# A change to a kernel

A Trainium2 kernel in raw Bass. Each change is traced through the code before it is run; then its result is given, and at the end why.

## The inputs

From the reference program:

~~~python
D_MODEL = 1024
BATCH = 1
SEQ = 512
DEPTH = 2
DEC_BATCH = 1
DEC_SEQ = 32
PAST_LEN = 256
CHUNK = 64
HEAD_DIM = 64
H_A = 8
H_B = 4
H_C = 16
D_A = H_A * HEAD_DIM
D_B = H_B * 2 * HEAD_DIM
D_C = H_C * HEAD_DIM
IN_AB = 3 * D_A + 3 * D_B
IN_C = 3 * D_C + H_C
A_LEFT_CHUNKS = 8
A_PAST = A_LEFT_CHUNKS * CHUNK
A_BAND = A_PAST + CHUNK
REL_CLIP = 128
D_FF = 2816
N_SUB = 3
MACARON_W = 0.5
Q_BLOCK = 128
EPS = 1e-6
NEG_INF = -1e30
FORGET_BIAS_INIT = 3.0
ATTN_SCALE = HEAD_DIM ** -0.5
kernel_name = 'hybrid_chunk_stream_encoder_step'
_drawn_inputs = setup_inputs
def setup_inputs(seed: int = 0) -> dict:
    key = jax.random.key(seed)
    ks = jax.random.split(key, 32)
    n_even = (DEPTH + 1) // 2
    n_odd = DEPTH // 2
    a_win = min(A_PAST, PAST_LEN)
    def nrm(k, shape, s):
        return jax.random.normal(k, shape, jnp.float32) * s
    return {
        'x_prompt': nrm(ks[0], (BATCH, SEQ, D_MODEL), 1.0),
        'x_sample': nrm(ks[1], (DEC_BATCH, DEC_SEQ, D_MODEL), 1.0),
        'c_prompt': nrm(ks[2], (BATCH, D_MODEL), 1.0),
        'c_sample': nrm(ks[3], (DEC_BATCH, D_MODEL), 1.0),
        'cache_a_k': nrm(ks[4], (n_even, DEC_BATCH, a_win, H_A, HEAD_DIM), 1.0),
        'cache_a_v': nrm(ks[5], (n_even, DEC_BATCH, a_win, H_A, HEAD_DIM), 1.0),
        'cache_b_k': nrm(ks[6], (n_even, DEC_BATCH, PAST_LEN, H_B, 2 * HEAD_DIM), 1.0),
        'cache_b_v': nrm(ks[7], (n_even, DEC_BATCH, PAST_LEN, H_B, 2 * HEAD_DIM), 1.0),
        'cache_c_k': nrm(ks[8], (n_odd, DEC_BATCH, PAST_LEN, H_C, HEAD_DIM), 1.0),
        'cache_c_v': nrm(ks[9], (n_odd, DEC_BATCH, PAST_LEN, H_C, HEAD_DIM), 1.0),
        'cache_c_logf': jax.nn.log_sigmoid(FORGET_BIAS_INIT + nrm(ks[10], (n_odd, DEC_BATCH, PAST_LEN, H_C), 1.0)),
        'w_ada': nrm(ks[11], (DEPTH, D_MODEL, 3 * N_SUB * D_MODEL), 0.1 * D_MODEL ** -0.5),
        'b_ada': nrm(ks[12], (DEPTH, 3 * N_SUB * D_MODEL), 0.02),
        'norm_pre': 1.0 + nrm(ks[13], (DEPTH, N_SUB, D_MODEL), 0.05),
        'norm_post': 1.0 + nrm(ks[14], (DEPTH, N_SUB, D_MODEL), 0.05),
        'ffn_w_gate': nrm(ks[15], (DEPTH, 2, D_MODEL, D_FF), D_MODEL ** -0.5),
        'ffn_w_up': nrm(ks[16], (DEPTH, 2, D_MODEL, D_FF), D_MODEL ** -0.5),
        'ffn_w_down': nrm(ks[17], (DEPTH, 2, D_FF, D_MODEL), D_FF ** -0.5),
        'w_in_ab': nrm(ks[18], (n_even, D_MODEL, IN_AB), D_MODEL ** -0.5),
        'w_out_ab': nrm(ks[19], (n_even, D_A + D_B, D_MODEL), (D_A + D_B) ** -0.5),
        'relpos_a': nrm(ks[20], (n_even, H_A, 2 * REL_CLIP + 1), 0.2),
        'lambda_b': nrm(ks[21], (n_even, 4, HEAD_DIM), 0.1),
        'subln_b': 1.0 + nrm(ks[22], (n_even, 2 * HEAD_DIM), 0.05),
        'w_in_c': nrm(ks[23], (n_odd, D_MODEL, IN_C), D_MODEL ** -0.5),
        'b_f': FORGET_BIAS_INIT + nrm(ks[24], (n_odd, H_C), 0.5),
        'w_out_c': nrm(ks[25], (n_odd, D_C, D_MODEL), D_C ** -0.5),
    }
def setup_inputs(seed=0):
    import zlib
    import numpy as np
    out = dict(_drawn_inputs(seed))
    spreads = {}
    factors = {'relpos_a': 2.927}
    for name, (base, spread) in spreads.items():
        noise = np.random.default_rng([zlib.crc32(name.encode()), seed]).standard_normal(out[name].shape)
        drawn = base * np.exp(spread * noise) if base else spread * noise
        out[name] = __import__('jax').numpy.asarray(drawn.astype(out[name].dtype))
    for name, factor in factors.items():
        out[name] = (out[name] * factor).astype(out[name].dtype)
    return out
~~~

## The kernel

This version passes the check below. Parts that the changes do not touch are left out, as marked.

~~~python
from contextlib import ExitStack
import numpy as np
import concourse.bass as bass
from concourse import mybir
F32 = mybir.dt.float32
F32R = mybir.dt.float32r
I32 = mybir.dt.int32
ALU = mybir.AluOpType
ACT = mybir.ActivationFunctionType
AX = mybir.AxisListType
P = 128
DM = 1024
KT = DM // P
SEQ, DEC, PAST = 512, 32, 256
TOK = SEQ + DEC
# ... lines 16 to 19 left out
QT = SEQ // P
D_FF = 2816
FT = D_FF // P
HD = 64
# ... lines 24 to 28 left out
PSLOTS = 4
NRAW, NREG = 4, 3
KIND = ["ffn", "ab", "ffn", "ffn", "c", "ffn"]
# ... lines 32 to 46 left out
POOL_X = [(6, 7)] * 6
APART = {"ffn": (7,), "ab": (6, 7), "c": (6, 7)}
NORM_V = [(0, 1)] * 5 + [(0, 1, 2, 3)]
FL_DECAY = 15
# ... lines 51 to 57 stand in the diff
           5: {}}
DN_JOBS = {0: {4 * i: 12 + i for i in range(4)}, 2: {5 * i: 22 + i for i in range(3)},
           3: {5 * i: 33 + i for i in range(3)}, 5: {}}
SEVEN = {5: range(5, FT)}
# ... lines 62 to 66 left out
def by_seven(j, f):
    return f in SEVEN.get(j, ())
# ... lines 69 to 87 left out
class Plan:
    def __init__(self):
        self.units = {}
        self.order = []
# ... lines 92 to 99 left out
    def load(self, name, tiles, split=True, hl=None, behind=None):
        slot = len(self.order) % NRAW
# ... lines 102 to 107 left out
        elif split:
# ... lines 109 to 143 left out
        both = [(("d", j, m, c), (0, 1)) for m in range(6) for c in range(3)] + [(("d", j, 6, 0), (0, 1))]
        late = [("d", j, 6, 1), ("d", j, 6, 2), ("d", j, 7, 0), ("d", j, 7, 1), ("d", j, 7, 2)]
    else:
        both = [(("o", j, m), (0, 1)) for m in range(2)]
        late = [("o", j, m) for m in range(2, KT)]
    return both, [(u, (0,)) for u in late], [(u, (1,)) for u in late]
# ... lines 150 to 234 left out
def program(nc, ins, outs):
# ... lines 236 to 269 left out
    with ExitStack() as ctx:
        def sem(name):
            return ctx.enter_context(nc.semaphore(name))
        cursor = [((nc.sbuf_base + 63) // 64) * 64]
        def sb_at(name, shape, dt, offset):
            return nc.alloc_sbuf_tensor_at(name, shape, dt, offset=offset)
        def size(shape):
            return int(np.prod(shape[1:])) * 4
        def sb(name, shape, dt=F32):
            t = sb_at(name, shape, dt, cursor[0])
            cursor[0] += (size(shape) + 31) // 32 * 32
            return t
# ... lines 282 to 286 left out
        h_hi = sb("h_hi", [P, KT, TOK], F32R)
        lo_at = cursor[0]
        h_lo = sb("h_lo", [P, KT, TOK], F32R)
        y = sb_at("y", [P, KT, TOK], F32, h_at)
# ... lines 291 to 297 stand in the diff
        mean_c = sb("mean_c", [P, 2, GT])
        acc_at = cursor[0]
        acc = sb("acc", [P, 2, JOB])
        rstd = sb_at("rstd", [P, 2, HALF], F32, acc_at)
        root = sb_at("root", [P, 2, 2, GT], F32, acc_at + size([1, 2, HALF]))
        q_c = sb_at("q_c", [P, 2, GT], F32, acc_at + size([1, 2, HALF]) + size([1, 2, 2, GT]))
        assert size([1, 2, HALF]) + size([1, 6, GT]) <= size([1, 2, JOB])
        ident = sb("ident", [P, P])
# ... lines 306 to 321 left out
        row_inv = sb("row_inv", [P, 10])
# ... lines 323 to 334 left out
        def slots(kind, n, at, cols=P):
            for i in range(n):
                hl = sb_at(f"{kind}_slot{i}", [P, 2, KT, cols], F32R, at + i * size([1, 2, KT, cols]))
# ... lines 338 to 342 left out
        for i in range(2):
            hl = sb_at(f"v_slot{i}", [P, 2, KT // 2, P], F32R, sums_at + i * size([1, 2, KT // 2, P]))
# ... lines 345 to 362 left out
        act_f = sb_at("act_f", [P, FT, TOK], F32, union + size([1, FT, TOK]))
        t_hi, t_lo, t_f = ({j: {} for j in SEVEN} for _ in range(3))
        for held, tiles in ((True, (6, 10, 14, 18)), (False, (14, 18, FT + 14, FT + 18))):
            for k, tile in enumerate(tiles):
                at = union + size([1, tile, TOK])
                hi = sb_at(f"t_hi{tile}_{held}", [P, 4, HALF], F32R, at)
                lo = sb_at(f"t_lo{tile}_{held}", [P, 4, HALF], F32R, at + size([1, 2, TOK]))
                whole = sb_at(f"t_f{tile}_{held}", [P, 4, HALF], F32, at + size([1, 2, TOK]))
# ... lines 371 to 373 left out
        slot_hi["b", 1], slot_lo["b", 1] = (sb_at(f"b_slot{t}", [P, KT, P], F32R, union + size([1, t, TOK]))
                                            for t in (12, FT + 12))
        x_nat = sb_at("x_nat", [P, QT + 1, DM], F32, union)
        rows_at = union + size([1, QT + 1, DM])
        c_rows = sb_at("c_rows", [16, P], F32, rows_at)
        norm_rows = sb_at("norm_rows", [96, P], F32, rows_at + 512)
        ada_rows = sb_at("ada_rows", [72, 2, P], F32, rows_at + 1024)
        lam_in = sb_at("lam_in", [P, 4, HD], F32, rows_at + 2048)
        rel_in = sb_at("rel_in", [8, 257], F32, rows_at + 3072)
        rel_rev = sb_at("rel_rev", [8, 384], F32, rows_at + 3072 + 1056)
        start_at = rows_at + 3072 + 1056 + 1536
        start_w = sb_at("start_w", [P, JOB_U * len(START), 2, JOB], F32, start_at)
        silu_at = start_at + size([1, JOB_U * len(START), 2, JOB])
        silu_pad = sb_at("silu_pad", [P, P + 32 * KT], F32, silu_at)
        silu_first = silu_pad[:, 0:P]
        silu_w = silu_pad[:, P:].rearrange("p (k c) -> p k c", c=32)
        sel4 = sb_at("sel4", [P, 2], F32, silu_at + size([1, P + 32 * KT]))
        assert silu_at + size([1, P + 32 * KT + 2]) <= end
        cursor[0] = union
        o_hi = sb("o_hi", [P, KT, TOK], F32R)
        o_lo = sb("o_lo", [P, KT, TOK], F32R)
# ... lines 395 to 398 left out
        v_nat = sb("v_nat", [P, 2, QT + 1, P])
        ck_nat = sb("ck_nat", [P, 2, 2, P])
        cv_nat = sb("cv_nat", [P, 2, 2, P])
# ... lines 402 to 409 stand in the diff
        b_nat = sb("b_nat", [P, 4, QT + 1, P])
        assert cursor[0] <= nc.sbuf_usable_end, (cursor[0], end)
        dist_i = sb_at("dist_i", [P, SEQ], I32, mixer_top + 8 * 1024 + 2048)
# ... lines 413 to 420 left out
        z_t = sb_at("z_t", [16, TOK], F32, mixer_top)
        e_t = sb_at("e_t", [16, TOK], F32, mixer_top + 2176)
        u_t = sb_at("u_t", [16, TOK], F32, mixer_top + 2 * 2176)
        l_t = sb_at("l_t", [16, TOK], F32, mixer_top + 3 * 2176)
        ones16 = sb_at("ones16", [16, TOK], F32, mixer_top + 4 * 2176)
# ... lines 426 to 428 left out
        ps_o = ctx.enter_context(nc.psum_tensor("ps_o", [P, 512], F32))
        def pair(a):
# ... lines 431 to 443 left out
        def start_bank(i):
            return (ps_o, lin[:, 1, :], lin[:, 2, :], lin[:, 3, :])[i]
# ... lines 446 to 449 left out
        def job_bank(n):
            return (ps_o, ps_t)[JOB_POS[n] % 2]
# ... lines 452 to 522 left out
        exp_done = sem("exp_done")
        inv_done = sem("inv_done")
        comb_half = sem("comb_half")
        comb_done = sem("comb_done")
# ... lines 527 to 534 stand in the diff
        b_std = sem("b_std")
        b_inv = sem("b_inv")
        b_scaled = sem("b_scaled")
        rel_done = sem("rel_done")
# ... lines 539 to 559 left out
        def mixer_counts(kind):
            c = [dict(s=0, tr=0, pv=0, ot=0, inv=0, comb=0) for _ in range(10)]
            for st in range(9):
                n = dict(c[st])
                k = who(kind, st - 1)
                if st >= 1:
                    n["s"] += 10
                    n["tr"] += 5 if k == "b" else 10
                    n["pv"] += 5
                    n["ot"] += 0 if k == "b" else 5
                    n["inv"] += 0 if k == "b" else 5
                    n["comb"] += 5 if k == "b" else 0
# ... lines 572 to 578 left out
        off = {"ab": dict(s=0, tr=0, pv=0, ot=0, inv=0, comb=0, ev=0), "c": dict(counts["ab"][9])}
        off["c"]["ev"] = 27
        off["c"]["ot"] += 8
        class Stage:
            def __init__(self, kind, st):
# ... lines 584 to 591 left out
                self.order = [(t, hh) for t in (3, 2, 1, 0, QT) for hh in (0, 1)]
            def at(self, key):
                return off[self.kind][key] + counts[self.kind][self.st][key]
            def ev(self):
                return off[self.kind]["ev"] + (3 + 3 * self.st if self.st else 3)
            def tile_of(self, p_off):
                p = self.st + p_off
                return p // 2 if self.kind == "ab" else p
# ... lines 600 to 611 left out
        def split_next(half_split, st, s):
            if st.new is not None and s >= 0 and s % 4 < 2 and s < 10:
                k = s // 4 + 1 + ahead(st)
# ... lines 615 to 617 left out
        def ahead(st):
            return st.kind == "c" and st.st == 1
        def lin_steps(st, s):
            if ahead(st):
                return {0: range(6), 1: (6,), 2: (7,), 4: (8,), 6: (9,), 8: (10,), 10: (11,)}.get(s, ())
            return (s,) if s < LIN_STEPS - 1 else ()
# ... lines 624 to 636 stand in the diff
                if st.att is not None and 0 <= j < 10 and (st.att != "b" or j % 2):
                    found.append((s, "probs"))
                if st.new is not None and s in TURN_STEPS[st.att]:
                    found.append((TURN_STEPS[st.att].index(s), "turn"))
            return found
        def turn_bank(st, i):
            return ps_o if st.st == 0 and i == 1 else ps_t
# ... lines 644 to 646 left out
        def first_bank(n):
            return (lin[:, 0, :], lin[:, 2, :], ps_t, ps_o)[n]
        def turn_to(n):
            return (lin[:, 1, :], ps_s[:, 1, :], lin[:, 0, :], lin[:, 2, :], ps_t, ps_o,
# ... lines 651 to 656 left out
        def late_tokens(buf, base, t):
            flat = buf[:].rearrange("p a b n -> p (a b n)") if len(buf.shape) == 4 else buf[:].rearrange("p a n -> p (a n)")
            c = base + t * P - HALF
            return flat[:, c:c + rows(t)]
# ... lines 661 to 665 left out
        def keys(t):
            return (t + 1) * P if t < QT else PAST + DEC
        def rows(t):
            return P if t < QT else DEC
        def score_bank(j, t):
            at = keys(1) if t == 0 else 0
            return ps_s[0:rows(t), j % 2, at:at + keys(t)]
# ... lines 673 to 688 left out
        def adds(j, a, m):
            before = sum(2 * (KT - 1 - len(APART[k])) for k in KIND[:j])
            order = item_order(KIND[j])
            return before + sum(0 < q < APART[KIND[j]][0] for q, _ in order[:order.index((m, a)) + 1])
        def slot_before(j, a, m):
            order = item_order(KIND[j])
# ... lines 695 to 723 left out
        def _(sp):
# ... lines 725 to 764 left out
            for j, kind in enumerate(KIND):
                if kind == "ffn":
                    for f in range(FT):
# ... lines 768 to 772 left out
                        if j == 0 and f == 3:
                            sp.wait_ge(rel_dram, 32)
                            sp.dma_start(rel_scratch[:, :, :], rel_rows.rearrange("h (o n) -> h o n", o=1)
                                         .broadcast_to([8, P, 384])).then_inc(rel_spread, 16)
# ... lines 777 to 814 left out
        def _(pool):
            nc.gpsimd.memset(silu_pad[:], 0.0).then_inc(silu_zero, 1)
            pool.dma_start(bf_col[:], b_f.rearrange("a h -> h a")).then_inc(bf_in, 16)
            nc.gpsimd.memset(ident[:], 0.0).then_inc(pool_const, 1)
# ... lines 819 to 830 left out
            pool.dma_start(lam_in[:].rearrange("p a d -> p (a d)"),
                           lambda_b[0].rearrange("(o a) d -> o (a d)", o=1).broadcast_to([P, 4 * HD])).then_inc(lam_landed, 16)
            pool.dma_start(sub_g[:], subln_b[0:1, :].broadcast_to([P, P])).then_inc(lam_landed, 16)
            pool.dma_start(rel_in[:], relpos[0]).then_inc(rel_dram, 16)
            def cross(j, m, a):
# ... lines 836 to 838 left out
                if m == 0:
                    nc.gpsimd.tensor_tensor(total, xs, ys, ALU.mult).then_inc(xy_added, 1)
# ... lines 841 to 902 left out
            def kv(st):
                if st.st < 8:
                    n = who(st.kind, st.st)
                    pool.wait_ge(pv_done, st.at("pv"))
                    settle(pool)
                    pool.dma_start(ck_nat[:, st.new], cache_in[n][0][st.tile_of(0)]).then_inc(cache_k[st.new], 16)
                    pool.dma_start(cv_nat[:, st.new], cache_in[n][1][st.tile_of(0)]).then_inc(cache_v[st.new], 16)
# ... lines 910 to 926 left out
                    for src, (dp, ds) in zip((k_nat, v_nat), kv_out[n]):
                        pool.dma_start(dp[st.tile_of(0)], src[:, st.new, 0:QT, :]).then_inc(kv_stored[st.new], 16)
                        pool.dma_start(ds[st.tile_of(0)], src[0:DEC, st.new, QT, :]).then_inc(kv_stored[st.new], 16)
# ... lines 930 to 952 left out
        def _(pe):
# ... lines 954 to 1226 left out
            nc.tensor.transpose(ps_s[:, 0, 0:16], c_rows[:], ident[0:16, 0:16])
            nc.tensor.transpose(ps_s[:, 0, 16:112], norm_rows[:], ident[0:96, 0:96]).then_inc(const_tr, 1)
            nc.tensor.transpose(ps_s[:, 1, 0:72], ada_rows[:, 0, :], ident[0:72, 0:72])
            nc.tensor.transpose(ps_s[:, 1, 72:144], ada_rows[:, 1, :], ident[0:72, 0:72]).then_inc(const_tr, 1)
            for _ in range(WARM):
                nc.tensor.transpose(ps_t[:, 0:P], ident[:], ident[:])
            pe.wait_ge(x_in, 32)
            for m in range(KT):
# ... lines 1235 to 1238 left out
                for t in range(QT):
                    nc.tensor.transpose(lin[:, 2 * (m % 2), t * P:(t + 1) * P], x_nat[:, t, m * P:(m + 1) * P], ident[:])
                nc.tensor.transpose(lin[:, 2 * (m % 2) + 1, 0:DEC], x_nat[0:DEC, QT, m * P:(m + 1) * P],
                                    ident[0:DEC, 0:DEC]).then_inc(xt_ps, 1)
                for _ in range(WARM_X):
                    nc.tensor.transpose(ps_t[:, 0:P], ident[:], ident[:])
# ... lines 1245 to 1263 left out
            def turn_forget():
                pe.wait_ge(fl_done, FL_DECAY)
                for t in range(QT + 1):
                    m = nc.tensor.transpose(ps_s[0:rows(t), 0, 16 * t:16 * t + 16],
                                            logf[:, t * P:t * P + rows(t)], ident[0:16, 0:16])
                m.then_inc(fl_ps, 1)
                for t in range(QT + 1):
                    t0 = t * P if t < QT else SEQ + PAST
                    m = nc.tensor.transpose(ps_s[0:rows(t), 1, 16 * t:16 * t + 16],
                                            decay[:, t0:t0 + rows(t)], ident[0:16, 0:16])
                m.then_inc(fl_ps, 1)
            def stage(st):
# ... lines 1276 to 1282 stand in the diff
                    out = (0, 1, 0)[k]
                    if part == 0 and part_half == 0:
                        pe.wait_ge(lo_done, u["idx"] + 1)
                        pe.wait_ge(kv_evac, evs + (0, 0 if st.st == 1 else -1, 1)[k])
# ... lines 1287 to 1296 left out
                def turn(i):
# ... lines 1298 to 1303 left out
                    elif i == 1:
# ... lines 1305 to 1309 left out
                    if i < 2:
                        for t in range(QT):
                            m = nc.tensor.transpose(turn_bank(st, i)[:, t * P:(t + 1) * P], src[:, t * P:(t + 1) * P],
                                                    ident[:])
                    else:
                        pe.wait_ge(cache_k[new], 16 * (st.same_new + 1))
                        nc.tensor.transpose(ps_t[0:DEC, 0:P], kT[:, new, SEQ:TOK], ident[:])
                        nc.tensor.transpose(ps_t[0:DEC, P:2 * P], vT[:, SEQ:TOK], ident[:])
                        for c in range(2):
                            m = nc.tensor.transpose(ps_t[:, (2 + c) * P:(3 + c) * P], ck_nat[:, new, c, :], ident[:])
# ... lines 1320 to 1322 left out
                def scores(j):
                    t, hh = order[j]
                    par, r = st.par, rows(order[j][0])
                    hs = slice(HD * hh, HD * hh + HD)
                    q0 = t * P if t < QT else SEQ
                    if j == 0:
                        if ahead(st):
# ... lines 1330 to 1339 left out
                    if t < QT:
                        m = nc.tensor.matmul(score_bank(j, t), lhs, kT[hs, par, 0:keys(t)],
# ... lines 1342 to 1347 left out
                    m.then_inc(s_ps, 1)
                def transpose_probs(j, q):
                    t = order[j][0]
                    slot = (j - 1 if att == "b" else j) % PSLOTS
# ... lines 1352 to 1358 stand in the diff
                    if t < QT:
                        for b in range(t + 1):
                            m = nc.tensor.transpose(ps_t[:, b * P:(b + 1) * P], probs[:, slot, b * P:(b + 1) * P], ident[:])
                    else:
                        for b in range(2):
                            nc.tensor.transpose(ps_t[:, b * P:b * P + DEC], probs[0:DEC, slot, b * P:(b + 1) * P],
                                                ident[0:DEC, 0:DEC])
                        m = nc.tensor.transpose(ps_t[0:DEC, 2 * P:2 * P + DEC], probs[0:DEC, slot, PAST:PAST + DEC],
                                                ident[0:DEC, 0:DEC])
                    m.then_inc(tr_ps, 1)
                def values(j, q):
                    t, hh = order[j]
# ... lines 1371 to 1377 stand in the diff
                    n = t + 1 if t < QT else 3
                    for b in range(n):
                        if t < QT:
                            lhs, rhs = probsT[:, q % 2, b, :], v_nat[:, par, b, :]
                        elif b < 2:
                            lhs, rhs = probsT[:, q % 2, b, 0:DEC], cv_nat[:, par, b, :]
                        else:
# ... lines 1385 to 1401 stand in the diff
                    blocks = t + 1 if t < QT else 3
                    for b in range(blocks):
                        for hh in (0, 1):
                            hs = slice(HD * hh, HD * hh + HD)
                            if t < QT:
                                lhs, rhs = v_nat[:, par, b, hs], probsT[:, hh, b, :]
                            elif b < 2:
# ... lines 1409 to 1411 left out
                            m = nc.tensor.matmul(ps_o[hs, c], lhs, rhs, start=b == 0, stop=b == blocks - 1)
                    m.then_inc(pv_done, 1)
                def turn_normed(hd, out, out_dec):
# ... lines 1415 to 1417 left out
                    else:
                        pe.wait_ge(o_lo_done, 20 + 2 * hd)
                    for t in range(QT):
                        m = nc.tensor.transpose(out[:, t * P:(t + 1) * P], b_nat[:, hd, t, :], ident[:])
                    m.then_inc(ot_ps, 1)
                    nc.tensor.transpose(out_dec, b_nat[0:DEC, hd, QT, :], ident[0:DEC, 0:DEC]).then_inc(ot_ps, 1)
                if st.st == 0:
                    head(st.j, st.kind)
                    if st.kind == "c":
                        pe.wait_ge(var_done, 2 * st.j + 2)
                        pe.wait_ge(fl_in, 16)
                        for t in range(2):
                            m = nc.tensor.transpose(ps_s[0:16, 0, t * P:(t + 1) * P], clf_nat[:, t, :], ident[:])
# ... lines 1431 to 1434 left out
                for s in range(STEPS + 2):
                    if st.new is not None:
                        for n in lin_steps(st, s):
                            if ahead(st) and n == 0:
                                pe.wait_ge(fl_done, 2)
                            if ahead(st) and n == 4:
# ... lines 1441 to 1443 left out
                    if st.st == 8:
                        for m, k in OUT_PART[st.kind].get(s, ()):
                            if k == 0:
                                pe.wait_ge(kv_evac, evs)
                            if k == OUT_LAST[st.kind]:
                                pe.wait_ge(o_lo_done, st.at("ot"))
                            if k > OUT_LAST[st.kind]:
                                pe.wait_ge(o_lo_done, st.at("ot") + 2 * (k - OUT_LAST[st.kind]))
                            out_part(st.j, m, k)
                    j = s - lag
# ... lines 1454 to 1456 left out
                        for part_half in last_halves(st, s):
                            lin_chunk(LIN_STEPS - 1, part_half)
                    j = s - lag - 1
# ... lines 1460 to 1466 stand in the diff
                            scores(s + i)
                    if st.new is not None and s in TURN_STEPS[att]:
                        turn(TURN_STEPS[att].index(s))
# ... lines 1470 to 1473 left out
            for j, kind in enumerate(KIND):
# ... lines 1475 to 1480 left out
                else:
                    stages(stage, kind)
                    pe.wait_ge(o_lo_done, off["c"]["ot"] if kind == "ab" else off["c"]["ot"] + 40)
# ... lines 1484 to 1486 left out
            for n, (src, a, t) in enumerate(nat_turns):
                if n == 0:
                    pe.wait_ge(y_done, last_before(last, 6, 1) + 1)
                elif n == 1:
                    pe.wait_ge(y_norm_v, y_norms(last, 0, KT - 1)[1])
                elif n < 10:
# ... lines 1493 to 1499 left out
                for k in range(4):
                    m = nc.tensor.transpose(turn_to(n)[0:rows(t), k * P:(k + 1) * P],
                                            (x if src == "x" else y)[:, 4 * a + k, t * P:t * P + rows(t)], ident[:])
                m.then_inc(nat_ps, 1)
        @block.scalar
        def _(act):
            def split(name):
# ... lines 1507 to 1516 left out
                nc.scalar.activation(w_all(dst, u["tiles"]), src, ACT.Copy).then_inc(hi_done, 1)
# ... lines 1518 to 1525 left out
            def take(j, m, a):
                n = last_before(j, m, a)
                i = n - 2 * KT * j
                act.wait_ge(unit_done, ws.count[item_unit(j, m), a])
                src = bank(2 * (m % 2) + a)
                gated = j + 1 < NSUB
                if m % JB == 0:
                    act.wait_ge(job_coef, JOB_POS[6 * j + 4 + m // JB] + 1)
                if m == 0:
                    act.wait_ge(mean_done, 2 + 2 * j)
                    dst = sums[:, a, 0:2, :]
                else:
                    q, b = slot_before(j, a, m)
                    if q in APART[KIND[j]]:
                        act.wait_ge(mean_done, 2 + 2 * j + b + 1)
                    elif q > 0:
                        act.wait_ge(sq_added, adds(j, b, q))
                    dst = square_slot(i)
                k = nc.scalar.activation(dst[:, 0, :], src, ACT.Square)
                cols = [(g, c, slice(c.start - a * HALF, c.stop - a * HALF)) for g, c in groups(a)]
                if gated:
                    for g, _, h in cols:
                        k = nc.scalar.activation(dst[:, 1, h], src[:, h], ACT.Square, scale=co_gate[:, gate_at(j), m, g:g + 1])
                k.then_inc(sq_done, 1)
                for g, c, h in cols:
                    k = nc.scalar.activation(y[:, m, c], src[:, h], ACT.Identity,
                                             scale=co_gate[:, gate_at(j), m, g:g + 1], bias=zero[:, 0:1])
                k.then_inc(y_done, 1)
# ... lines 1554 to 1564 left out
            def rstd_out(j, a):
                act.wait_ge(spread_done, rstd_at(j, a, 1))
                nc.scalar.activation(rstd[:, a, :], root_bank(j, a, 1), ACT.Copy).then_inc(rstd_done, 1)
# ... lines 1568 to 1599 left out
            def late_high(j, f):
# ... lines 1601 to 1603 left out
                nc.scalar.activation(act_hi[:, f, :], act_f[:, f, :], ACT.Copy).then_inc(act_hi_done, 1)
            def seven_item(j, f, i):
# ... lines 1606 to 1609 left out
                def keep(part, src, dst):
                    act.wait_ge(unit_done, ws.count[(part, j, f), 1])
                    nc.scalar.activation(kept(j, dst), src, ACT.Copy).then_inc(part_copied, 1)
# ... lines 1613 to 1790 left out
            def project_mixer(j, kind):
                act.wait_ge(s_ps, off["c"]["s"] * (1 if kind == "ab" else 2))
                act.wait_ge(pv_done, off["c"]["pv"] + (40 if kind == "c" else 0))
# ... lines 1794 to 1821 left out
            for m in range(KT):
                if m in X_ACT:
                    act.wait_ge(xt_ps, m + 1)
                    nc.scalar.activation(x[:, m, :], turned_x0(m), ACT.Copy).then_inc(x_copied_a, 1)
# ... lines 1826 to 1830 left out
                nc.scalar.activation(sums[:, :, 0, :] if m == 0 else two(work[:, m % 2, :]), two(src),
                                     ACT.Square).then_inc(x_squared, 1)
            def rows_of(i):
                act.wait_ge(rows_ps, i + 1)
                nc.scalar.activation(start_rows(i), start_bank(i)[:, :], ACT.Copy).then_inc(rows_out, 1)
# ... lines 1836 to 1868 left out
            def stage(st):
                order, att = st.order, st.att
                plan_t = tr_plan(st)
                def evac(k, a=None):
# ... lines 1873 to 1875 left out
                    src = pair((0, 1, 0)[k]) if a is None else bank((0, 2, 3)[k])
                    nc.scalar.activation(two(dst) if a is None else dst[:, half(a)], src, ACT.Copy,
                                         scale=HD ** -0.5 if k == 2 else 1.0).then_inc(kv_evac, 1)
                def empty_turn(i):
                    n = plan_t.index((i, "turn"))
                    act.wait_ge(tr_ps, st.at("tr") + n + 1)
                    if i < 2:
# ... lines 1883 to 1885 left out
                        nc.scalar.activation(dst, turn_bank(st, i)[:, :], ACT.Copy).then_inc(tr_out, 1)
                    else:
                        nc.scalar.activation(k_nat[0:DEC, st.new, QT, :], ps_t[0:DEC, 0:P], ACT.Copy)
                        nc.scalar.activation(v_nat[0:DEC, st.new, QT, :], ps_t[0:DEC, P:2 * P], ACT.Copy)
                        nc.scalar.activation(ckT[:, st.new, :], ps_t[:, 2 * P:4 * P], ACT.Copy).then_inc(tr_out, 1)
                def empty_probs(j, q, lag):
                    t = order[j][0]
                    act.wait_ge(tr_ps, st.at("tr") + plan_t.index((j + lag, "probs")) + 1)
                    if q >= 2:
                        act.wait_ge(pv_done, st.at("pv") + (q - 1 if att == "b" else q // 2))
                    dst = probsT[:, q % 2]
                    if t < QT:
                        nc.scalar.activation(dst[:, 0:t + 1, :].rearrange("p b n -> p (b n)"),
                                             ps_t[:, 0:(t + 1) * P], ACT.Copy).then_inc(tr_out, 1)
                    else:
                        nc.scalar.activation(dst[:, 0:2, 0:DEC],
                                             ps_t[:, 0:2 * P].rearrange("p (b n) -> p b n", b=2)[:, :, 0:DEC], ACT.Copy)
                        nc.scalar.activation(dst[0:DEC, 2, 0:DEC], ps_t[0:DEC, 2 * P:2 * P + DEC], ACT.Copy)\
                            .then_inc(tr_out, 1)
                def exps(j):
                    t = order[j][0]
                    r, n = rows(t), keys(t)
                    act.wait_ge(s_maxed, st.at("s") + j + 1)
# ... lines 1909 to 1936 stand in the diff
                    if att == "b" and st.st == 8 and s in (0, 2, 4):
                        normed_hi(s // 2, lin[:, 2, :], lin[:, 3, 0:DEC])
                    if att == "b" and st.st == 8 and s == 13:
# ... lines 1940 to 1945 left out
                    if st.st == 8 and s in (3, 6):
                        split(("o", st.j, s // 3))
                    if st.st == 8 and s == 11:
# ... lines 1949 to 1966 stand in the diff
                    if st.new is not None and s in TURN_STEPS[att][0:2]:
                        empty_turn(TURN_STEPS[att].index(s))
                    if st.st == 8 and s == 9:
# ... lines 1970 to 1979 left out
            def normed_hi(hd, src, src_dec):
                act.wait_ge(ot_ps, 2 * hd + 1)
                nc.scalar.activation(o_hi[:, 4 + hd, 0:SEQ], src, ACT.Copy).then_inc(o_hi_done, 1)
                act.wait_ge(ot_ps, 2 * hd + 2)
                nc.scalar.activation(o_hi[:, 4 + hd, SEQ:TOK], src_dec, ACT.Copy).then_inc(o_hi_done, 1)
            def empty_forget():
                for n, (dst, k) in enumerate(((lf_nat, 0), (dqT, 1))):
                    act.wait_ge(fl_ps, 2 + n)
                    nc.scalar.activation(dst[:, 0:QT, :], ps_s[:, k, 0:64].rearrange("p (t h) -> p t h", h=16),
                                         ACT.Copy).then_inc(fl_act, 1)
                    nc.scalar.activation(dst[0:DEC, QT, :], ps_s[0:DEC, k, 64:80], ACT.Copy).then_inc(fl_act, 1)
# ... lines 1991 to 2001 left out
        def _(dve):
# ... lines 2003 to 2034 left out
            def block_lows(j, ks):
                for k in ks:
                    dve.wait_ge(t_hi_done, 4 * seven_before(j) + T_ORDER.index(k) + 1)
                    nc.vector.scalar_tensor_tensor(t_lo[j][k][:], t_f[j][k][:], -1.0 if k < 3 else 1.0,
                                                   t_hi[j][k][:].bitcast(F32), ALU.mult, ALU.subtract).then_inc(t_lo_done, 1)
# ... lines 2040 to 2115 left out
            def fold(nth):
                dve.wait_ge(acc_step, 16 * nth + 16)
                step(nc.vector.tensor_tensor(acc[0:HD, 0, :], acc[0:HD, 0, :], acc[HD:P, 0, :], ALU.add))
                nc.vector.tensor_tensor(acc[HD:P, 0, :], acc[0:HD, 1, :], acc[HD:P, 1, :], ALU.add).then_inc(acc_folded, 1)
            def coefs(n):
# ... lines 2121 to 2144 left out
                if KIND[j] == "ffn":
                    nc.vector.tensor_scalar(g, g, 0.5, None, ALU.mult).then_inc(job_coef, 1)
# ... lines 2147 to 2226 left out
            def product(j, i):
# ... lines 2228 to 2231 left out
                nc.vector.tensor_tensor(hidden_work(i), hidden_work(i), gate_out(i, True), ALU.mult).then_inc(prod_done, 1)
# ... lines 2233 to 2246 left out
            def last_tokens():
                dve.wait_ge(std_done, rstd_at(NSUB - 1, 0, 1) + 1)
                nc.vector.reciprocal(row_inv[:, 0:4], row_sum[:, 0:4])
                nc.vector.reciprocal(row_inv[0:DEC, 4:6], row_sum[0:DEC, 4:6]).then_inc(root_done, 1)
                dve.wait_ge(root_done, rstd_at(NSUB - 1, 0, 1) + 1)
                for n, (a, t) in enumerate(nat_last):
# ... lines 2253 to 2255 left out
                    nc.vector.scalar_tensor_tensor(x_nat[0:r, t, c], turn_to(turn_of("y", n))[0:r, :], row_inv[0:r, k:k + 1],
                                                   x_nat[0:r, t, c], ALU.mult, ALU.add).then_inc(nat_v, 1)
# ... lines 2258 to 2467 left out
            lam_p = xy[:, 0:2 * HD].rearrange("p (a d) -> p a d", a=2)
            nc.vector.tensor_tensor(lam_p, lam_in[:, 0:4:2, :], lam_in[:, 1:4:2, :], ALU.mult).then_inc(lam_done, 1)
# ... lines 2470 to 2477 left out
            step(nc.vector.tensor_scalar(sub_g[:], sub_g[:], 1.0 - LAM_INIT, None, ALU.mult))
            dve.wait_ge(rel_dram, 16)
            nc.vector.tensor_copy(rel_rev[:, P - 1:3 * P], rel_in[:, ::-1]).then_inc(rel_done, 1)
            nc.vector.tensor_copy(rel_rev[:, 0:P - 1], rel_in[:, 2 * REL:2 * REL + 1].broadcast_to([8, P - 1]))\
# ... lines 2482 to 2501 left out
            def first_stage(st):
# ... lines 2503 to 2505 left out
                else:
# ... lines 2507 to 2510 left out
                    step(nc.vector.memset(rel_bias[0:HD, :, 2 * P - HD:2 * P], NEG))
                    step(nc.vector.tensor_copy(dist[:], dist_i[:]))
                    step(nc.vector.scalar_tensor_tensor(dist[:], dist[:], -1.0, dist[:], ALU.mult, ALU.max))
                    step(nc.vector.memset(dist[0:HD, SEQ - HD:SEQ], 1e35))
                    nc.vector.memset(b_sq[:], 1.0).then_inc(b_inv, 1)
                    dve.wait_ge(b_inv, 1)
# ... lines 2517 to 2523 stand in the diff
                    dst = probs[0:r, j % PSLOTS, :]
                    src = score_bank(j, t)
                    dve.wait_ge(s_ps, st.at("s") + (j + 3 if t == 1 else j + 1))
                    if j >= PSLOTS and (att != "b" or j % 2 == 0):
                        at = j - PSLOTS + lag + (att == "b")
                        dve.wait_ge(tr_ps, st.at("tr") + tr_plan(st).index((at, "probs")) + 1)
                    if att == "a":
                        hd = 2 * st.tile_of(-1) + hh
# ... lines 2532 to 2538 left out
                    elif att == "b":
                        d0 = SEQ - P - (t * P if t < QT else PAST)
                        i = nc.vector.scalar_tensor_tensor(dst[:, 0:n], dist[0:r, d0:d0 + n],
                                                           neg_slope[0:r, bass.ds(st.tile_of(-1), 1)],
                                                           src[:, 0:n], ALU.mult, ALU.add)
                    else:
                        hd = 2 * st.tile_of(-1) + hh
# ... lines 2546 to 2548 left out
                        if j == 8 and ahead(st):
# ... lines 2550 to 2557 left out
                        dve.wait_ge(masked, st.at("s") - off["c"]["s"] + j + 1)
                    nc.vector.tensor_reduce(neg_max[0:r, j:j + 1], dst[:, 0:n], AX.X, ALU.max, negate=True)\
                        .then_inc(s_maxed, 1)
                def invert(j):
# ... lines 2562 to 2574 stand in the diff
                    a, b = (2 * q) % PSLOTS, (2 * q + 1) % PSLOTS
                    dve.wait_ge(inv_done, st.at("s") + 2 * q + 2)
                    nc.vector.tensor_scalar(probs[0:r, b, 0:n], probs[0:r, b, 0:n], row_inv[0:r, 2 * q + 1:2 * q + 2],
                                            lam[0:r, 7:8], ALU.mult, ALU.mult).then_inc(comb_half, 1)
                    dve.wait_ge(comb_half, st.at("comb") + q + 1)
                    nc.vector.scalar_tensor_tensor(probs[0:r, a, 0:n], probs[0:r, a, 0:n], row_inv[0:r, 2 * q:2 * q + 1],
                                                   probs[0:r, b, 0:n], ALU.mult, ALU.add).then_inc(comb_done, 1)
# ... lines 2582 to 2623 stand in the diff
                        if s == 1:
                            b_inverse(0, 3)
                        for n in range(2 * s - 2, min(2 * s, 15)):
                            b_scale(n // 5, n % 5)
                    if att != "b" or s not in (10, 11):
                        split_next(half_split, st, s - 1)
                    elif s == 11:
# ... lines 2631 to 2636 left out
            def b_scale(hd, t):
                r = rows(t)
                i = nc.vector.scalar_tensor_tensor(b_nat[0:r, hd, t, :], b_nat[0:r, hd, t, :], b_sq[0:r, hd, t:t + 1],
                                                   sub_g[0:r, :], ALU.mult, ALU.mult)
                if t == QT:
                    i.then_inc(b_scaled, 1)
            def normed_lo(hd, src, src_dec):
                dve.wait_ge(o_hi_done, 20 + 2 * hd + 1)
                nc.vector.tensor_tensor(o_lo[:, 4 + hd, 0:SEQ], src, o_hi[:, 4 + hd, 0:SEQ].bitcast(F32),
                                        ALU.subtract).then_inc(o_lo_done, 1)
                dve.wait_ge(o_hi_done, 20 + 2 * hd + 2)
                nc.vector.tensor_tensor(o_lo[:, 4 + hd, SEQ:TOK], src_dec, o_hi[:, 4 + hd, SEQ:TOK].bitcast(F32),
                                        ALU.subtract).then_inc(o_lo_done, 1)
            def forget_gate():
# ... lines 2651 to 2664 left out
                fl(nc.vector.scalar_tensor_tensor(e_t[:], z_t[:], -1.0, z_t[:], ALU.mult, ALU.min))
# ... lines 2666 to 2671 left out
                fl(nc.vector.tensor_tensor(e_t[:], e_t[:], logf[:], ALU.mult))
# ... lines 2673 to 2675 left out
                fl(nc.vector.tensor_tensor_scan(decay[:, 0:SEQ], ones16[:, 0:SEQ], logf[:, 0:SEQ], 0.0,
                                                ALU.mult, ALU.add), False)
                fl(nc.vector.tensor_tensor_scan(decay[:, SEQ + PAST:], ones16[:, 0:DEC], logf[:, SEQ:TOK], 0.0,
                                                ALU.mult, ALU.add), False)
# ... lines 2680 to 2720 left out
~~~

## The check

Each version is built for the chip and then run in the instruction-level simulator with its race detector on. The run must end, and the outputs must be finite and agree with the reference within bounds. A version can fail by a data race, a semaphore race, a deadlock, NaN or inf, wrong values, a read of memory that it has not written, or a refusal by the build. The simulator fills memory that was never written with NaN and refuses most reads of bytes that still belong to an earlier tile. The race detector takes semaphore waits and drains, with what follows from them, as order. Queue order serves between TensorE's matmuls and transposes, except in the row-tile case below; on another engine it does not order a compute instruction's write after an earlier compute instruction's read, whatever the distance. It also counts as data races, when nothing orders them, two engines on one PSUM bank and 32-partition quadrant, reads included; two matmuls from different row tiles of one tiling mode into one bank and quadrant; and two Pool instructions in which different Q7 cores both read or both write the same 16 partitions, the cores being counted from each operand's start partition. A wait on an engine's compute instruction covers its earlier compute instructions. Most reads of SBUF or PSUM bytes last written under another tensor's name are refused, padding included.

## Change 1, to the kernel above

~~~diff
--- before.py
+++ after.py
@@ -51,7 +51,7 @@
 STEPS = 14
 LIN_STEPS = 12
 SCORE_STEPS = {0: 2, 2: 2, 4: 4, 8: 2}
-TURN_STEPS = {"a": (4, 8, 12), "c": (4, 8, 12), "b": (5, 9, 13), None: (4, 8, 12)}
+TURN_STEPS = {"a": (5, 9, 13), "c": (5, 9, 13), "b": (5, 9, 13), None: (5, 9, 13)}
 GU_JOBS = {0: {f: 4 + i for i, f in enumerate((4, 6, 8, 10, 12, 14, 16, 18))},
            2: {f: 16 + i for i, f in enumerate((4, 7, 10, 13, 16, 19))},
            3: {f: 25 + i for i, f in enumerate((4, 6, 8, 10, 12, 14, 16, 18))},
@@ -291,7 +291,6 @@
         pre = sb_at("pre", [P, KT, TOK], F32, lo_at)
         work_at = cursor[0]
         work = sb("work", [P, 2, TOK])
-        inv_wide = sb_at("inv_wide", [P, 2, P], F32, work_at)
         sums_at = cursor[0]
         sums = sb("sums", [P, 2, 3, HALF])
         xy = sb("xy", [P, TOK])
@@ -402,8 +401,7 @@
         ckT = sb("ckT", [P, 2, PAST])
         probs = sb("probs", [P, PSLOTS, SEQ])
         probsT = sb("probsT", [P, 2, QT, P])
-        o_nat = sb("o_nat", [P, 2, P])
-        inv_t = sb("inv_t", [P, 2, P])
+        o_nat = sb("o_nat", [P, P])
         mixer_top = cursor[0]
         rel_bias = sb("rel_bias", [P, 8, 2 * P])
         dist = sb("dist", [P, SEQ])
@@ -527,8 +525,7 @@
         pv_done = sem("pv_done")
         o_read = sem("o_read")
         ot_ps = sem("ot_ps")
-        inv_out = sem("inv_out")
-        inv_spread = sem("inv_spread")
+        prob_scaled = sem("prob_scaled")
         o_hi_done = sem("o_hi_done")
         o_lo_done = sem("o_lo_done")
         b_sq_done = sem("b_sq_done")
@@ -624,13 +621,11 @@
         def last_halves(st, s):
             if ahead(st):
                 return ()
-            if st.att == "b":
-                return {11: (0,), 12: (1,)}.get(s, ())
-            return (0, 1) if s == 11 else ()
+            return {11: (0,), 12: (1,)}.get(s, ())
         def evac_steps(st):
-            return (1, 4, 12) if ahead(st) else (4, 8, 13 if st.att == "b" else 12)
+            return (1, 4, 12) if ahead(st) else (4, 8, 13)
         def tr_plan(st):
-            lag = 3 if st.att == "b" else 2
+            lag = 3
             found = []
             for s in range(STEPS + 2):
                 j = s - lag
@@ -1276,7 +1271,7 @@
                 order = st.order
                 att = st.att
                 evs = st.ev()
-                lag = 3 if att == "b" else 2
+                lag = 3
                 def lin_chunk(s, part_half):
                     k, part = divmod(s, 4)
                     u = st.unit(k)
@@ -1352,7 +1347,7 @@
                     if att == "b":
                         pe.wait_ge(comb_done, st.at("comb") + q + 1)
                     else:
-                        pe.wait_ge(exp_done, st.at("s") + j + 1)
+                        pe.wait_ge(prob_scaled, 2 * st.at("inv") + j + 1)
                     wait_tr(st.at("tr") + tr_plan(st).index((j + lag, "probs")))
                     if t == QT:
                         settle(pe)
@@ -1371,7 +1366,7 @@
                     r, par = rows(t), st.par
                     pe.wait_ge(tr_out, st.at("tr") + tr_plan(st).index((j + lag, "probs")) + 1)
                     if q >= 1:
-                        pe.wait_ge(o_read, st.at("pv") + q)
+                        pe.wait_ge(o_read, st.at("comb") + q)
                     if t == QT:
                         pe.wait_ge(cache_v[par], 16 * (st.same_att + 1))
                     out = ps_o[0:r, (q % 2) * P:(q % 2) * P + P]
@@ -1385,17 +1380,12 @@
                             lhs, rhs = probsT[0:DEC, q % 2, b, 0:DEC], v_nat[0:DEC, par, QT, :]
                         m = nc.tensor.matmul(out, lhs, rhs, start=b == 0, stop=b == n - 1)
                     m.then_inc(pv_done, 1)
-                def turn_inverse(n):
-                    t = order[2 * n][0]
-                    r = rows(t)
-                    pe.wait_ge(inv_spread, st.at("inv") + n + 1)
-                    pe.wait_ge(o_read, st.at("pv") + n)
-                    nc.tensor.transpose(ps_o[:, (2 + n % 2) * P:(2 + n % 2) * P + r], inv_wide[0:r, n % 2, :],
-                                        ident[0:r, 0:r])
                 def pair_values(n):
                     t = order[2 * n][0]
                     r, par = rows(t), st.par
                     pe.wait_ge(tr_out, st.at("tr") + tr_plan(st).index((2 * n + 1 + lag, "probs")) + 1)
+                    if n >= 2:
+                        pe.wait_ge(o_lo_done, st.at("ot") + n - 1)
                     if t == QT:
                         pe.wait_ge(cache_v[par], 16 * (st.same_att + 1))
                     c = slice((n % 2) * P, (n % 2) * P + r)
@@ -1460,7 +1450,6 @@
                     if att == "b" and 0 <= j < 10 and j % 2:
                         values(j, j // 2)
                     if att != "b" and 0 <= j < 10 and j % 2:
-                        turn_inverse(j // 2)
                         pair_values(j // 2)
                     if s in SCORE_STEPS:
                         for i in range(SCORE_STEPS[s]):
@@ -1909,28 +1898,24 @@
                     nc.scalar.activation(probs[0:r, j % PSLOTS, 0:n], probs[0:r, j % PSLOTS, 0:n], ACT.Exp,
                                          bias=neg_max[0:r, j:j + 1], accum_out=row_sum[0:r, j:j + 1])\
                         .then_inc(exp_done, 1)
-                def inv_copy(q):
-                    r = rows(order[2 * q][0])
-                    act.wait_ge(pv_done, st.at("pv") + q + 1)
-                    nc.scalar.activation(inv_t[:, q % 2, 0:r], ps_o[:, (2 + q % 2) * P:(2 + q % 2) * P + r], ACT.Copy)\
-                        .then_inc(inv_out, 1)
                 def out_hi(q):
                     t = order[2 * q][0]
                     r = rows(t)
-                    act.wait_ge(o_read, st.at("pv") + q + 1)
-                    nc.scalar.activation(o_hi[:, st.tile_of(-1), t * P:t * P + r], o_nat[:, q % 2, 0:r], ACT.Copy)\
+                    act.wait_ge(pv_done, st.at("pv") + q + 1)
+                    nc.scalar.activation(o_hi[:, st.tile_of(-1), t * P:t * P + r],
+                                         ps_o[:, (q % 2) * P:(q % 2) * P + r], ACT.Copy)\
                         .then_inc(o_hi_done, 1)
                 def b_square(q):
                     t = order[2 * q][0]
                     r = rows(t)
-                    act.wait_ge(o_read, st.at("pv") + q + 1)
+                    act.wait_ge(o_read, st.at("comb") + q + 1)
                     act.wait_ge(b_sq_done, 5 * st.tile_of(-1) + q)
-                    nc.scalar.activation(o_nat[0:r, 0, :], b_nat[0:r, st.tile_of(-1), t, :], ACT.Square,
+                    nc.scalar.activation(o_nat[0:r, :], b_nat[0:r, st.tile_of(-1), t, :], ACT.Square,
                                          accum_out=b_sq[0:r, st.tile_of(-1), t:t + 1]).then_inc(b_sq_done, 1)
                 if st.st == 0:
                     first_stage(st, evac, empty_turn)
                     return
-                lag = 3 if att == "b" else 2
+                lag = 3
                 if st.kind == "ab" and st.st == 7:
                     b_root(0, 3)
                 for s in range(STEPS + 2):
@@ -1949,18 +1934,12 @@
                         for par in range(2):
                             act.wait_ge(kv_stored[par], 256 * (1 + (st.kind == "c")))
                         split(("o", st.j, 4))
-                    j = s - lag - 2
+                    j = s - lag
+                    if 0 <= j < 10 and (j % 2 if att == "b" else True):
+                        empty_probs(j, j // 2 if att == "b" else j, lag)
+                    j = s - lag - 1
                     if att != "b" and 0 <= j < 10 and j % 2:
                         out_hi(j // 2)
-                    j = s - lag
-                    if s == 10 and att != "b":
-                        empty_probs(j, j, lag)
-                    j = s - lag - 1
-                    if att != "b" and 0 <= j < 10 and j % 2:
-                        inv_copy(j // 2)
-                    j = s - lag
-                    if 0 <= j < 10 and (j % 2 if att == "b" else s != 10):
-                        empty_probs(j, j // 2 if att == "b" else j, lag)
                     j = s - lag - 2
                     if 0 <= j < 10 and j % 2 and att == "b":
                         b_square(j // 2)
@@ -2517,7 +2496,7 @@
                 split(("q", j, 1, int(st.kind == "c")))
             def stage(st):
                 order, att = st.order, st.att
-                lag = 3 if att == "b" else 2
+                lag = 3
                 def add_bias(j):
                     t, hh = order[j]
                     r, n = rows(t), keys(t)
@@ -2562,13 +2541,12 @@
                     r = rows(order[j][0])
                     dve.wait_ge(exp_done, st.at("s") + j + 1)
                     nc.vector.reciprocal(row_inv[0:r, j:j + 1], row_sum[0:r, j:j + 1]).then_inc(inv_done, 1)
-                    if att == "b" or j % 2 == 0:
-                        return
-                    n = j // 2
+                def scale_probs(j):
+                    t = order[j][0]
+                    r, n = rows(t), keys(t)
                     dve.wait_ge(inv_done, st.at("s") + j + 1)
-                    pair = row_inv[0:r, j - 1:j + 1].rearrange("p (h o) -> p h o", o=1)
-                    nc.vector.tensor_copy(inv_wide[0:r, n % 2, :].rearrange("p (h d) -> p h d", h=2),
-                                          pair.broadcast_to([r, 2, HD])).then_inc(inv_spread, 1)
+                    nc.vector.tensor_scalar(probs[0:r, j % PSLOTS, 0:n], probs[0:r, j % PSLOTS, 0:n],
+                                            row_inv[0:r, j:j + 1], None, ALU.mult).then_inc(prob_scaled, 1)
                 def combine(q):
                     t = order[2 * q][0]
                     r, n = rows(t), keys(t)
@@ -2582,42 +2560,37 @@
                 def take(q):
                     t = order[2 * q][0]
                     r = rows(t)
-                    if att == "b":
-                        dve.wait_ge(pv_done, st.at("pv") + q + 1)
-                        nc.vector.tensor_copy(b_nat[0:r, st.tile_of(-1), t, :], ps_o[0:r, (q % 2) * P:(q % 2) * P + P])\
-                            .then_inc(o_read, 1)
-                        return
-                    dve.wait_ge(inv_out, st.at("inv") + q + 1)
-                    nc.vector.tensor_tensor(o_nat[:, q % 2, 0:r], ps_o[:, (q % 2) * P:(q % 2) * P + r],
-                                            inv_t[:, q % 2, 0:r], ALU.mult).then_inc(o_read, 1)
+                    dve.wait_ge(pv_done, st.at("pv") + q + 1)
+                    nc.vector.tensor_copy(b_nat[0:r, st.tile_of(-1), t, :], ps_o[0:r, (q % 2) * P:(q % 2) * P + P])\
+                        .then_inc(o_read, 1)
                 def out_lo(q):
                     t = order[2 * q][0]
                     r = rows(t)
                     dve.wait_ge(o_hi_done, st.at("ot") + q + 1)
                     c = slice(t * P, t * P + r)
-                    nc.vector.tensor_tensor(o_lo[:, st.tile_of(-1), c], o_nat[:, q % 2, 0:r],
+                    nc.vector.tensor_tensor(o_lo[:, st.tile_of(-1), c], ps_o[:, (q % 2) * P:(q % 2) * P + r],
                                             o_hi[:, st.tile_of(-1), c].bitcast(F32), ALU.subtract).then_inc(o_lo_done, 1)
                 if st.st == 0:
                     first_stage(st)
                     return
-                lag = 3 if att == "b" else 2
+                lag = 3
                 for s in range(STEPS + 2):
                     if st.st == 8 and s in (4, 7, 11):
                         split(("o", st.j, {4: 1, 7: 2, 11: 3}[s]))
                     j = s - 2
                     if 0 <= j < 10:
                         invert(j)
-                        if att == "b" and j % 2:
+                        if att != "b":
+                            scale_probs(j)
+                        elif j % 2:
                             combine(j // 2)
                     j = s - lag - 1
                     if att == "b" and 0 <= j < 10 and j % 2:
                         take(j // 2)
                     if s < 10:
                         add_bias(s)
-                    if att != "b" and 0 <= j - 1 < 10 and j % 2 == 0:
-                        out_lo((j - 1) // 2)
                     if att != "b" and 0 <= j < 10 and j % 2:
-                        take(j // 2)
+                        out_lo(j // 2)
                     if att == "b" and st.st == 8 and s in (1, 3, 5):
                         normed_lo(s // 2, lin[:, 2, :], lin[:, 3, 0:DEC])
                     if st.kind == "ab" and st.st == 7 and 1 <= s <= 8:
~~~

### Trace

1. Hunks in order.
- TURN_STEPS: all (5, 9, 13).
- `inv_wide` (over `work`) removed. `o_nat` becomes [P, P] and `inv_t` goes, so `mixer_top` drops by 1536 bytes per partition.
- Semaphores `inv_out` and `inv_spread` go; `prob_scaled` is new.
- `last_halves`, `evac_steps`, `tr_plan`: lag 3 for every kind.
- PE: `transpose_probs` waits on `prob_scaled`; `values` counts `o_read` by `comb`; `turn_inverse` removed; `pair_values` gets an `o_lo_done` wait for n >= 2.
- ACT: `inv_copy` removed; `out_hi` reads `ps_o`; `b_square` uses the new `o_nat` and the `comb` base; loop reordered.
- DVE: `scale_probs` added; `take` only for "b"; `out_lo` reads `ps_o`, at j = s-4.

2. Space. Buffers only shrink, and the tensors based on `mixer_top` move down together. Nothing new is placed, so the limits hold.

3. Are the `prob_scaled` numbers right? The wait is `2 * st.at("inv") + j + 1`. `n["inv"] += 0 if k == "b" else 5`, so each non-b stage adds 5, doubled to 10, equal to its ten `scale_probs`. At the start of "c", off inv is 20, giving 40 = 4 stages × 10. `o_read` now rises only in `take` for "b", five per stage, matching `comb`. Both bases are consistent.

4. Is `scale_probs` ordered and legal? It works in SBUF in place, with a [P, 1] fp32 scalar. `invert(j)` waits `exp_done` j+1 and increments `inv_done`; `scale_probs` waits `inv_done` j+1. The Trainium skill says a same-engine read-after-write on VectorE needs such a wait, and it is there. Transpose j waits for the scaling. Slot reuse: `add_bias(j)` for j >= 4 waits on `tr_ps` for (j-4+3, "probs"), which is transpose j-4 in the new plan. Closed.

5. Is there a deadlock in the first trips? DVE s=5 runs `invert(3)`, `scale_probs(3)`, `add_bias(5)`, then `out_lo(0)`, which waits `o_hi_done` 1. ACT s=5 runs `empty_probs(2)`, then `out_hi(0)`, which waits for the first `pv_done`. PE s=5 needs transpose 2 (DVE scaling at s=4) and then `pair_values(0)`, which needs `tr_out` of probs 1 (ACT s=4). `add_bias(5)` has t=1 and waits for eight scores; PE issues scores 4 to 7 at s=4. No cycle. `pair_values(2)` at s=9 waits for `out_lo(0)` from s=5. At the end, `pair_values(4)` at s=13 waits for `out_lo(2)` from DVE s=9. No cycle there either.

6. Who holds the `ps_o` bank now? `ps_o` is [P, 512] fp32, 2 KiB, one bank. `pair_values(n)` writes columns (n%2)*P on both partition halves; `out_hi` (ACT) and `out_lo` (DVE) read the same bank in all four quadrants. The Trainium skill gives the rule by bank and quadrant, not by address: disjoint columns still collide. So `pair_values(n)` must follow both readers of n-1, whereas the removed `turn_inverse` waited `o_read >= st.at("pv") + n`, every earlier read. The new wait, `st.at("ot") + n - 1`, covers `out_lo(n-2)` only.

7. n=1 has no explicit wait: is it open? On PE, `pair_values(1)` is at s = 7. Its `tr_out` wait is for probs 3, emptied by ACT at s=6, after `out_hi(0)` at s=5, so the ACT read is covered. For DVE, PE step 7 has `j = s - lag` = 4 before the `pair_values` block; the call lies in left-out lines, but its place is fixed by `tr_plan` and by the waits, with step 7 holding probs 4. That transpose waits `prob_scaled` 5, from DVE s=6, after `out_lo(0)` at s=5. A wait on an engine's compute instruction covers its earlier compute instructions, so n=1 is ordered.

8. Middle trips. For n=2, PE s=9 has transpose 6, waiting for scaling 6 at DVE s=8, after `out_lo(1)` at s=7. For n=3, PE s=11 has transpose 8, scaled at DVE s=10, after `out_lo(2)` at s=9. Both are closed by the transpose one step ahead, not by the `o_lo_done` wait.

9. Last trip, n=4, PE s=13: j = s-lag = 10, so there is no transpose. The latest, transpose 9 at s=12, waits `prob_scaled` 10, from DVE s=11. In that DVE step the order is `invert(9)`, `scale_probs(9)`, then `out_lo(3)`, so the scaling comes before `out_lo(3)` and does not cover it. The explicit wait is `ot + 3`, which is `out_lo(2)`. The `tr_out` wait for probs 9 reaches ACT s=12, after `out_hi(3)` at s=11; ACT waits there on `tr_ps` and on `pv_done` 4, neither following `out_lo(3)`. `cache_v` is a DMA count.

10. Does another PE wait at s=12 or 13 close it? `last_halves` gives `lin_chunk(11, 1)` at s=12, whose printed waits apply only for part 0, while chunk 11 is part 3; its other lines are left out. `split_next` on DVE stops at its s=9, run at DVE s=10, before `out_lo(3)`. Scores end at s=8. `turn` at 13 is issued after `pair_values(4)`. No printed line orders `out_lo(3)` before `pair_values(4)`.

11. What meets: DVE `out_lo(3)` reads `ps_o[:, 128:256]` for t=0 on all partitions; PE `pair_values(4)` writes `ps_o[hs, 0:32]` on both halves. Same bank, same quadrants, different columns, no order. Both become free after `out_hi(3)`: DVE through `o_hi_done`, PE through ACT's `empty_probs(9)`. The detector goes by order, so slack in time does not help.

12. Remaining places. Stage ends: the next stage's first `ps_o` write needs its own scaled or combined probs, issued on DVE after `out_lo(4)`; ordered. `out_hi(q)` and `out_lo(q)` are chained by `o_hi_done`. `o_nat` is rewritten behind the `b_sq_done` wait.

13. Forecast: counts, slots and progress hold. The one hole is the last pair of every non-b stage, where the bank shared by `out_lo(3)` and `pair_values(4)` has no ordering wait. This should be reported as a PSUM bank race, first in the first "a" stage. The residual doubt is a wait in the left-out lines of `lin_chunk`.

Verdict before the run: it fails with a data race (chance of passing: 12 in 100).

### Result

The version failed with a data race.

~~~text
PsumBankConflict: PSUM bank conflict (core 0): PE WRITE(ps_o) and the earlier DVE READ(ps_o) both use PSUM bank 7, partitions 0-31, and nothing orders them: the earlier instruction is DVE instruction #603 and engine PE is only synchronized with DVE instructions through #602.
Prior Instruction I-26910 : DVE TensorTensor wait:S[o_hi_done]>=4 out=[dt.float32r@o_lo_136_set:[[4352, 128], [1, 128]]] in=[dt.float32@ps_o_set+128:[[512, 128], [1, 128]], dt.float32@o_hi_135_set:[[4352, 128], [1, 128]]] op=AluOpType.subtract  update:S[o_lo_done]++1
Current Instruction I-6139 :  PE Matmult wait:S[cache_v0]>=16 out=[dt.float32@ps_o_set:[[512, 64], [1, 32]]] in=[dt.float32@probsT_146_set:[[1024, 128], [1, 32]], dt.float32@cv_nat_143_set:[[512, 128], [1, 64]]] start_tensor_calc=True stop_tensor_calc=False tile_size=(128, 64) tile_position=(0, 0) 
~~~

## Trying a fix

Step 11, resting on step 9, found this fault. DVE #603 is `out_lo(3)`: it waits for `o_hi_done` 4 and reads `ps_o` from column 128. The matmul into 32 columns after `cache_v0` is `pair_values(4)`. PE knows DVE through #602, likely `scale_probs(9)`. `pair_values` must wait for `out_lo(n - 1)`.

~~~diff
--- before.py
+++ after.py
@@ -1385,6 +1385,6 @@
                     r, par = rows(t), st.par
                     pe.wait_ge(tr_out, st.at("tr") + tr_plan(st).index((2 * n + 1 + lag, "probs")) + 1)
-                    if n >= 2:
-                        pe.wait_ge(o_lo_done, st.at("ot") + n - 1)
+                    if n >= 1:
+                        pe.wait_ge(o_lo_done, st.at("ot") + n)
                     if t == QT:
                         pe.wait_ge(cache_v[par], 16 * (st.same_att + 1))
~~~

The count `st.at("ot") + n` reaches `out_lo(n - 1)`, which itself follows `out_hi(n - 1)`, so both readers of the bank finish before the next pair. `out_lo(3)` runs at DVE s=11 and needs only `pair_values(3)` from PE s=11, so the wait at s=13 closes no cycle; earlier pairs have the same two-step distance. The base matches the one `out_lo` uses for `o_hi_done`. What remains is a second fault in later stages or left-out lines. Chance of passing: 85 in 100.

The patched version passed the check.

The run confirms that `ot + n` closes the reported race without deadlock in the simulator; the patched version was not run on a chip. The patch cures the fault. It gives up the overlap of `pair_values(4)` with `out_lo(3)`; for n = 1 to 3 the order already held. The "needs only `pair_values(3)`" written before the run is false: `out_lo(3)` waits on ACT's `out_hi(3)`, queued behind `empty_probs(8)`. No other printed place needs mending.

## Why change 1 failed

The deciding rule is in the Trainium skill's page on PSUM: two engines may not touch one bank and 32-partition quadrant at once, even at disjoint columns. Before the change, `out_lo` read `o_nat`, and `turn_inverse` waited for `take(n-1)`, the last reader of `ps_o`, ahead of `pair_values(n)`.

A chip could be harmed too: the skill measures a read meeting a TensorE write at disjoint columns as `PSUM_COLLISION` with wrong data. Whether the two overlap in time there is not run.

The trace in hindsight. The forecast was right, and by the true cause. Steps 9 and 11 decided it and hold.

Step 7 leaned on a left-out call site for the transpose, and steps 10 and 13 left open a hidden wait in `lin_chunk`. The message settles, for the stage that it reports, that no such wait covers `out_lo(3)`. Step 13's "one hole" misses a second pair from the same missing order: ACT's `out_hi(4)` reads the bank after `pair_values(4)`, and no printed line ordered it after DVE's read in `out_lo(3)`. The patch orders this pair too, since `out_hi(4)` waits through `pv_done` for `pair_values(4)`. It also fits steps 7 and 8: the report is for `pair_values(4)`, not an earlier pair. The patched version passed, so no second fault lay behind this one in the check.

To carry over. When a change makes readers use a PSUM bank directly and drops the old guard, check that each write or read by another engine is ordered against the previous group's reads, before or after them, anywhere in the same bank and quadrant, not just in the same columns, and run the last trip, where ordering borrowed from the next step's work ends.
